# A change to a kernel

A Trainium2 kernel in raw Bass. Each change is traced through the code before it is run; then its result is given, and at the end why.

## The inputs

From the reference program:

~~~python
D_MODEL = 2048
BATCH = 1
SEQ = 256
DEPTH = 2
HEAD_DIM = 128
BLOCK = 128
A_HEADS = D_MODEL // (2 * HEAD_DIM)
DILATED_GROUPS = ((128, 1), (512, 4), (2048, 16))
B_HEADS = D_MODEL // (2 * HEAD_DIM)
MLA_Q_LORA = 512
MLA_KV_LORA = 256
MLA_NOPE = 128
MLA_ROPE = 64
MLA_V = 128
C_HEADS = D_MODEL // HEAD_DIM
PEER_HEADS = 8
PEER_N_KEYS = 128
PEER_N_EXPERTS = PEER_N_KEYS * PEER_N_KEYS
PEER_TOPK = 16
PEER_QUERY_DIM = 256
PEER_HALF = PEER_QUERY_DIM // 2
PEER_CHUNK = 128
ROPE_THETA = 10000.0
LN_EPS = 1e-5
RMS_EPS = 1e-6
NEG_INF = -1e30
DN_ALPHA = (2 * DEPTH) ** 0.25
DN_BETA = (8 * DEPTH) ** -0.25
N_EVEN = (DEPTH + 1) // 2
N_ODD = DEPTH // 2
A_QKV = 3 * A_HEADS * HEAD_DIM
EVEN_IN = A_QKV + MLA_Q_LORA + MLA_KV_LORA + MLA_ROPE
EVEN_MIX = A_HEADS * HEAD_DIM + B_HEADS * MLA_V
ODD_IN = 3 * C_HEADS * HEAD_DIM
ODD_MIX = C_HEADS * HEAD_DIM
kernel_name = "hybrid_dilated_mla_stickbreak_peer_deepnorm"
_drawn_inputs = setup_inputs
def setup_inputs(seed: int = 0) -> dict:
    key = jax.random.key(seed)
    ks = jax.random.split(key, 16)
    f32 = jnp.float32
    def nrm(k, shape, scale):
        return jax.random.normal(k, shape, f32) * scale
    return {
        "x": nrm(ks[0], (BATCH, SEQ, D_MODEL), 1.0),
        "a_w_in": nrm(ks[1], (N_EVEN, D_MODEL, EVEN_IN), D_MODEL ** -0.5),
        "b_q_norm": 1.0 + nrm(ks[2], (N_EVEN, MLA_Q_LORA), 0.01),
        "b_w_q_b": nrm(ks[3], (N_EVEN, MLA_Q_LORA, B_HEADS * (MLA_NOPE + MLA_ROPE)), MLA_Q_LORA ** -0.5),
        "b_kv_norm": 1.0 + nrm(ks[4], (N_EVEN, MLA_KV_LORA), 0.01),
        "b_w_kv_b": nrm(ks[5], (N_EVEN, MLA_KV_LORA, B_HEADS * (MLA_NOPE + MLA_V)), MLA_KV_LORA ** -0.5),
        "ab_w_out": nrm(ks[6], (N_EVEN, EVEN_MIX, D_MODEL), DN_BETA * EVEN_MIX ** -0.5),
        "c_w_in": nrm(ks[7], (N_ODD, D_MODEL, ODD_IN), D_MODEL ** -0.5),
        "c_w_out": nrm(ks[8], (N_ODD, ODD_MIX, D_MODEL), DN_BETA * ODD_MIX ** -0.5),
        "peer_w_query": nrm(ks[9], (DEPTH, D_MODEL, PEER_HEADS * PEER_QUERY_DIM), D_MODEL ** -0.5),
        "peer_sub_keys": nrm(ks[10], (DEPTH, PEER_HEADS, 2, PEER_N_KEYS, PEER_HALF), PEER_HALF ** -0.5),
        "peer_u": nrm(ks[11], (DEPTH, PEER_N_EXPERTS, D_MODEL), D_MODEL ** -0.5),
        "peer_v": nrm(ks[12], (DEPTH, PEER_N_EXPERTS, D_MODEL), DN_BETA),
        "ln_gain": 1.0 + nrm(ks[13], (DEPTH, 2, D_MODEL), 0.01),
        "ln_bias": nrm(ks[14], (DEPTH, 2, D_MODEL), 0.01),
    }
def setup_inputs(seed=0):
    import zlib
    import numpy as np
    out = dict(_drawn_inputs(seed))
    spreads = {}
    factors = {'b_q_norm': 5.438, 'b_kv_norm': 4.971}
    for name, (base, spread) in spreads.items():
        noise = np.random.default_rng([zlib.crc32(name.encode()), seed]).standard_normal(out[name].shape)
        drawn = base * np.exp(spread * noise) if base else spread * noise
        out[name] = __import__('jax').numpy.asarray(drawn.astype(out[name].dtype))
    for name, factor in factors.items():
        out[name] = (out[name] * factor).astype(out[name].dtype)
    return out
~~~

## The kernel

This version passes the check below. Parts that the changes do not touch are left out, as marked.

~~~python
from contextlib import ExitStack
import concourse.bass as bass
import concourse.mybir as mybir
import numpy as np
from concourse.alu_op_type import AluOpType as ALU
ACT = mybir.ActivationFunctionType
AX = mybir.AxisListType
F32 = mybir.dt.float32
F32R = mybir.dt.float32r
U32 = mybir.dt.uint32
P = 128
D = 2048
T = 256
TILES = T // P
KC = D // P
UNIT = 1024
STAGES = 4
HALF = UNIT // 2
SPLITS = 4
HEADS = 8
# ... lines 21 to 23 left out
Q_LORA = 512
KV_LORA = 256
ROPE = 64
# ... lines 27 to 38 left out
PICK_PARTS = 46
LATE_CHUNK = 6
LATE_CHUNKS = (P - CUT) // LATE_CHUNK
# ... lines 42 to 47 stand in the diff
class At:
    def __init__(self, c, i=None, step=0):
        self.c, self.i, self.step = c, i, step
    def plus(self, n):
        return At(self.c + n, self.i, self.step)
    def times(self, n):
        return At(self.c * n, self.i, self.step * n)
    def index(self):
        return self.c if self.i is None else self.i * self.step + self.c
    def slot(self, ring):
        return self.c % ring
    def turn(self, ring, more=0, each=1):
        c = (self.c // ring + more) * each
        return c if self.i is None else self.i * (self.step // ring * each) + c
def repeat(eng, first, last, step, body, peel=0):
    for c in range(first, first + peel):
        body(At(c))
    first += peel
    n = (last - first) // step
    if n >= 2:
        with eng.Fori(0, n) as i:
            for r in range(step):
                body(At(first + r, i, step))
        first += n * step
    for c in range(first, last):
        body(At(c))
# ... lines 74 to 76 left out
def decoder(nc, t):
    with ExitStack() as ctx:
# ... lines 79 to 81 left out
        def sem(name):
            if name not in sems:
                sems[name] = ctx.enter_context(nc.semaphore(name))
            return sems[name]
        arena = sb("arena", [P, P, T])
        xT = sb("xT", [P, KC, 2, T], F32R)
        stage = sb("stage", [P, STAGES, UNIT])
        w_hi = sb("w_hi", [P, SPLITS, HALF], F32R)
        w_lo = sb("w_lo", [P, SPLITS, HALF], F32R)
# ... lines 91 to 93 left out
        hot1 = sb("hot1", [P, 2, GROUP, P])
        hot2 = sb("hot2", [P, 2, GROUP * CUT])
        small = sb("small", [P, 224])
# ... lines 97 to 105 stand in the diff
        gate_sum = small[:, 160:176].rearrange("p (m h) -> p m h", m=2)
        gate_inv = small[:, 176:192].rearrange("p (m h) -> p m h", m=2)
        ln_eps, rms_eps = small[:, 192:193], small[:, 193:194]
        def blocks(first, count):
# ... lines 110 to 115 stand in the diff
        CQN, CKVN, QB, KN = 31, 35, 37, 49
        val_b = blocks(57, 8).rearrange("p (m d) -> p m d", m=2)
        w_qb = blocks(65, 24).rearrange("p (k n) -> p k n", k=4)
        w_kvb = blocks(89, 16).rearrange("p (k n) -> p k n", k=2)
        even_masks = blocks(105, 5)[:, 0:1152].rearrange("p (k n) -> p k n", k=3)
        trig = arena[:, 110:114, :]
        rot_a, rot_b = hot1[:, 0, 0, :], hot1[:, 0, 1, :]
# ... lines 123 to 126 left out
        rotated, rotated_b = (blocks(at, 4).rearrange("p (r n) -> p r n", r=2)
# ... lines 128 to 157 left out
        base, at = {}, 0
# ... lines 159 to 162 left out
        first_block, at = {}, 0
# ... lines 164 to 166 left out
        def n_blocks(name):
            return t[name].shape[0] // 2
        staged = [sem(f"staged{s}") for s in range(STAGES)]
        hi_ready = [sem(f"hi_ready{s}") for s in range(SPLITS)]
        lo_ready = [sem(f"lo_ready{s}") for s in range(SPLITS)]
        used = [sem(f"used{s}") for s in range(SPLITS)]
        half_ready = [sem(f"half_ready{s}") for s in range(2)]
        bank_free = [sem(f"bank_free{s}") for s in range(2)]
# ... lines 175 to 184 left out
        def _(sp):
            for name, _ in order:
                units = t[name]
                def load(a, units=units, name=name):
                    g = a.plus(base[name])
                    second = g.times(2).plus(1)
                    wait_round(sp, lo_ready[second.slot(SPLITS)],
                               second.turn(SPLITS, 1 - 2 * STAGES // SPLITS))
# ... lines 193 to 239 stand in the diff
                act.wait_ge(staged[g.slot(STAGES)], g.turn(STAGES, 1, 16))
                for q in range(2):
                    h = g.times(2).plus(q)
                    wait_round(act, used[h.slot(SPLITS)], h.turn(SPLITS))
                    nc.scalar.activation(w_hi[:, h.slot(SPLITS), :],
                                         stage[:, g.slot(STAGES), HALF * q:HALF * q + HALF],
                                         ACT.Copy).then_inc(hi_ready[h.slot(SPLITS)], 1)
            def token_splits(name, first=0, last=None):
                last = t[name].shape[0] if last is None else last
                repeat(act, base[name] + first, base[name] + last, STAGES, split_hi)
            def copy_half(name, b):
                last = b.times(4).plus(2 * base[name] + 3)
                act.wait_ge(used[last.slot(SPLITS)], last.turn(SPLITS, 1))
                k = b.plus(first_block[name])
# ... lines 254 to 266 stand in the diff
                name = f"u{layer}"
                def splits(b):
                    split_hi(b.times(2).plus(base[name]))
                    split_hi(b.times(2).plus(base[name] + 1))
                def wait_added(b):
                    k = b.plus(first_block[name])
                    act.wait_ge(bank_free[k.slot(2)], k.turn(2, 1))
# ... lines 274 to 281 left out
                def c_out(g):
# ... lines 283 to 285 left out
                    nc.scalar.activation(by_group[:, CUT:P, g.index(), :], c, ACT.Copy).then_inc(
# ... lines 287 to 358 left out
            def x_hi(k):
                for g in range(8):
                    m, q = divmod(g, 4)
# ... lines 362 to 373 stand in the diff
                act.wait_ge(bank_free[(b22 - 1) % 2], (b22 - 1) // 2 + 1)
                nc.scalar.activation(squares, blocks(CQ_AT, 6), ACT.Square).then_inc(sem("sq"), 1)
            def root_latents():
                act.wait_ge(sem("sq_ps"), 1)
                act.wait_ge(sem("eps_set"), 1)
                nc.scalar.activation(rms[:, 0, :], ps[:, 2, 0:T], ACT.Sqrt, bias=rms_eps,
                                     scale=1.0 / Q_LORA)
                nc.scalar.activation(rms[:, 1, :], ps[:, 2, T:2 * T], ACT.Sqrt, bias=rms_eps,
                                     scale=1.0 / KV_LORA).then_inc(sem("rms_std"), 1)
            def latent_out(n):
# ... lines 384 to 389 left out
                nc.scalar.activation(dst, ps[:, n % 2, :], ACT.Copy).then_inc(sem("mla_out"), 1)
# ... lines 391 to 423 left out
            def stick_log(h):
# ... lines 425 to 427 left out
                nc.scalar.activation(z_log[:, h % 2, :], z_exp[:, h % 2, :], ACT.Ln,
                                     bias=1.0).then_inc(sem("log_ready"), 1)
            def stick_att(h):
# ... lines 431 to 433 left out
                nc.scalar.activation(att[:, h % 2, :], ps[:, 4 + h % 2, 0:384], ACT.Exp).then_inc(
                    sem("att_ready"), 1)
            def scores_out(layer):
                for n in range(8):
                    act.wait_ge(sem(f"score_ps{layer}"), n + 1)
                    nc.scalar.activation(
                        scores[:, 4 * n:4 * n + 4, :].rearrange("p s n -> p (s n)"),
                        ps[:, 2 + n % 2, :], ACT.Copy).then_inc(sem(f"scores{layer}"), 1)
            def values(layer):
# ... lines 443 to 446 left out
                def row(b, more=True):
                    split_hi(b.times(2).plus(base[name]))
                    split_hi(b.times(2).plus(base[name] + 1))
                    if more:
                        h_hi(b.plus(1))
                for s in range(2):
                    act.wait_ge(group_out[s], GROUPS * (layer + 1))
                    act.wait_ge(half_free[s], (P - CUT) // 2 * (layer + 1))
                h_hi(At(0))
# ... lines 456 to 461 stand in the diff
            square_latents()
            token_splits("even_v", 4, 8)
# ... lines 464 to 471 left out
            for k in range(SOFT_STEPS):
                if k < 7:
                    latent_out(2 * k)
                    latent_out(2 * k + 1)
# ... lines 476 to 489 stand in the diff
                    token_splits("odd_v")
                    for n in range(8):
# ... lines 492 to 497 left out
                    for k in range(STICK_STEPS):
                        for part, h in beside(k, ((stick_abs, 1), (stick_exp, 2), (stick_log, 3),
# ... lines 500 to 506 stand in the diff
            count = [0]
            def settle(ins):
                count[0] += 1
                ins.then_inc(sem("dve_steps"), 1)
                dve.wait_ge(sem("dve_steps"), count[0])
            def split_lo(g):
                for q in range(2):
                    h = g.times(2).plus(q)
                    dve.wait_ge(hi_ready[h.slot(SPLITS)], h.turn(SPLITS, 1))
                    nc.vector.tensor_tensor(w_lo[:, h.slot(SPLITS), :],
                                            stage[:, g.slot(STAGES), HALF * q:HALF * q + HALF],
                                            w_hi[:, h.slot(SPLITS), :].bitcast(F32),
                                            ALU.subtract).then_inc(lo_ready[h.slot(SPLITS)], 1)
            def token_splits(name, first=0, last=None):
                last = t[name].shape[0] if last is None else last
                repeat(dve, base[name] + first, base[name] + last, STAGES, split_lo)
            def add_up(name, b, dest):
                k = b.plus(first_block[name])
                dve.wait_ge(half_ready[k.slot(2)], k.turn(2, 1))
                nc.vector.tensor_tensor(arena[:, b.plus(dest).index(), :], ps[:, k.slot(2), 0:T],
                                        half_sum[:, k.slot(2), :], ALU.add).then_inc(
# ... lines 528 to 591 stand in the diff
                    nc.vector.scalar_tensor_tensor(
                        out=arena[:, CQN + j, :], in0=arena[:, CQ_AT + j, :],
                        scalar=q_gain[:, j:j + 1], in1=rms[:, 0, :], op0=ALU.mult, op1=ALU.mult)
                for j in range(2):
                    last = nc.vector.scalar_tensor_tensor(
                        out=arena[:, CKVN + j, :], in0=arena[:, CKV_AT + j, :],
                        scalar=kv_gain[:, j:j + 1], in1=rms[:, 1, :], op0=ALU.mult, op1=ALU.mult)
                last.then_inc(sem("latents"), 1)
            def rotate(n, at, count, which):
# ... lines 601 to 607 stand in the diff
                    y, ps[:, n % 2, 0:count * T].rearrange("p (b t) -> p b t", b=count), sin,
                    ALU.mult)
                settle(nc.vector.tensor_tensor(x, x, cos, ALU.mult))
                nc.vector.tensor_tensor(x, x, y, ALU.add).then_inc(sem("roped"), 1)
# ... lines 612 to 735 left out
                def splits(b):
                    split_lo(b.times(2).plus(base[name]))
                    split_lo(b.times(2).plus(base[name] + 1))
# ... lines 739 to 815 left out
            def values(layer):
                name = f"v{layer}"
                def h_lo(b):
                    dve.wait_ge(sem(f"h_hi{layer}"), b.turn(1, 1))
                    nc.vector.tensor_tensor(xT[:, b.slot(2), 1, :], arena[:, b.index(), :],
                                            xT[:, b.slot(2), 0, :].bitcast(F32),
                                            ALU.subtract).then_inc(sem(f"h_lo{layer}"), 1)
                def row(b, more=True):
                    split_lo(b.times(2).plus(base[name]))
                    split_lo(b.times(2).plus(base[name] + 1))
                    if more:
                        h_lo(b.plus(1))
                h_lo(At(0))
                repeat(dve, 0, P - 2, 2, row)
                row(At(P - 2))
# ... lines 831 to 848 stand in the diff
                if k == 7:
# ... lines 850 to 865 stand in the diff
                    q = blocks(OQ_AT, 16)
                    nc.vector.tensor_scalar(q, q, A_SCALE, None, ALU.mult).then_inc(
                        sem("q_scaled"), 1)
                    token_splits("odd_v")
                    dve.wait_ge(sem("odd_in"), 16)
                    for k in range(STICK_STEPS):
                        for part, h in beside(k, ((stick_max, 2), (stick_rest, 4), (head_lo1, 8)),
# ... lines 873 to 902 stand in the diff
                    lo = w_lo[:, h.slot(SPLITS), :].rearrange("p (k n) -> p k n", k=4)
                    for c in range(4):
                        kc = 4 * q + c
                        both = xT[:, kc, :, :].rearrange("p s t -> p (s t)")
                        if kc < KC - 1:
                            mm(bank, hi[:, c, :], both, kc == 0, False)
                            last = mm(bank[:, 0:T], lo[:, c, :], xT[:, kc, 0, :], False, False)
                        else:
# ... lines 911 to 919 stand in the diff
                    pe.wait_ge(lo_ready[h.slot(SPLITS)], h.turn(SPLITS, 1))
                    hi, lo = w_hi[:, h.slot(SPLITS), :], w_lo[:, h.slot(SPLITS), :]
                    for m in range(2):
                        xh, xl = (lhs[:, s, m * P:(m + 1) * P] for s in range(2))
                        out = ps[:, banks[m] + c, :]
                        mm(out, xh, hi, start, False)
# ... lines 926 to 947 stand in the diff
                    mm(ps[:, 2, 0:T], ones, squares[:, T * k:T * k + T], k == 0, k == 3)
                for k in range(2):
                    last = mm(ps[:, 2, T:2 * T], ones, squares[:, T * (4 + k):T * (5 + k)], k == 0,
                              k == 1)
                last.then_inc(sem("sq_ps"), 1)
            def latent_product(n):
# ... lines 954 to 960 stand in the diff
                    w, kc, at = (w_qb, 4, CQN) if n < 6 else (w_kvb, 2, CKVN)
                    for j in range(2):
# ... lines 963 to 966 left out
                else:
                    m, c = divmod(n - 10, 2)
                    for k in range(2):
                        last = mm(bank, arena[:, CKVN + k, m * P:(m + 1) * P],
# ... lines 971 to 990 stand in the diff
                    pe.wait_ge(sem("max_ready"), h - 1)
                if h < HEADS:
                    parts = [(arena[:, Q_AT + h, :], arena[:, K_AT + h, :])]
                else:
                    j = h - HEADS
                    half = slice(ROPE * (j % 2), ROPE * (j % 2) + ROPE)
# ... lines 997 to 1012 left out
            def head(layer, h, weights, ready, val, col):
                pe.wait_ge(sem(ready), h + 1)
# ... lines 1015 to 1056 left out
            def experts(layer):
# ... lines 1058 to 1067 left out
                def group(late, g):
                    k = group_at(layer, late, g)
                    wait_round(pe, group_out[k.slot(2)], k.turn(2))
                    pe.wait_ge(hots_ready[k.slot(2)], k.turn(2, 1))
# ... lines 1072 to 1089 left out
                turn_picks()
                one(At(PICK_PARTS + 1))
                repeat(pe, 0, GROUPS // 4, 1, building, peel=1)
# ... lines 1093 to 1103 stand in the diff
                row(At(0), start=True)
# ... lines 1105 to 1114 stand in the diff
                if k < 7:
                    latent_product(2 * k)
                    latent_product(2 * k + 1)
                if k == 0:
                    pe.wait_ge(sem("va_out"), 1)
                if k == 7:
                    pe.wait_ge(sem("mla_out"), 14)
# ... lines 1122 to 1147 stand in the diff
                    pe.wait_ge(sem("vc_out"), 1)
                    pe.wait_ge(sem("q_scaled"), 1)
                    pe.wait_ge(sem("odd_in"), 16)
                    for k in range(STICK_STEPS):
                        for part, h in beside(k, ((stick_z, 0), (stick_suffix, 5), (head_odd, 7)),
# ... lines 1153 to 1162 stand in the diff
        w.reshape(2, 8, P, n, P).transpose(3, 0, 2, 1, 4).reshape(2 * n, P, UNIT))
def token_units(w):
    n = w.shape[1] // UNIT
# ... lines 1166 to 1183 left out
    trig = np.stack([*angles(64), *angles(32)], 1)
    q, k = np.arange(T)[:, None], np.arange(T)[None, :]
    back = q - k
    count = (((back >= 0) & (back <= 128)).astype(np.float32) + ((back >= 0) & (back % 4 == 0))
             + ((back >= 0) & (back % 16 == 0)))
# ... lines 1189 to 1244 left out
~~~

## The check

Each version is built for the chip and then run in the instruction-level simulator with its race detector on. The run must end, and the outputs must be finite and agree with the reference within bounds. A version can fail by a data race, a semaphore race, a deadlock, NaN or inf, wrong values, a read of memory that it has not written, or a refusal by the build. The simulator fills memory that was never written with NaN and refuses most reads of bytes that still belong to an earlier tile.

## Change 1, to the kernel above

~~~diff
--- before.py
+++ after.py
@@ -42,6 +42,8 @@
 LATE_GROUPS = GROUPS // LATE_CHUNKS
 BESIDE = (0, 1, 2, 3, 4, 6, 8)
 WIDE = 64
+TURN_BANKS = 6
+ROPE_FROM = 4
 SOFT_STEPS = 2 * HEADS + 8
 STICK_STEPS = C_HEADS + 9
 Z_BANKS = (2, 3, 0, 1)
@@ -97,9 +99,8 @@
         ps = ctx.enter_context(nc.psum_tensor("ps", [P, 8, 512], F32))
         ident, ones, iota = (const[:, k, :] for k in range(3))
         q_gain, kv_gain = small[:, 0:4], small[:, 4:6]
-        mean_var = small[:, 8:12].rearrange("p (m k) -> p m k", m=2)
-        rstd = small[:, 12:14]
-        bn = small[:, 16:64].rearrange("p (m c k) -> p m c k", m=2, c=4)
+        neg_mean, total, var_sum, rstd = (small[:, at:at + 2] for at in (8, 10, 12, 14))
+        sums = small[:, 16:24].rearrange("p (m c) -> p m c", m=2)
         neg_max = small[:, 64:96].rearrange("p (h m) -> p h m", m=2)
         row_sum = small[:, 96:128].rearrange("p (h m) -> p h m", m=2)
         inv_sum = small[:, 128:160].rearrange("p (h m) -> p h m", m=2)
@@ -110,6 +111,8 @@
             return arena[:, first:first + count, :].rearrange("p b t -> p (b t)")
         residual = blocks(0, 16).rearrange("p (m d) -> p m d", m=2)
         gain, bias = blocks(16, 8), blocks(24, 8)
+        scaled = blocks(32, 16).rearrange("p (m d) -> p m d", m=2)
+        centred, deviation = blocks(80, 8), blocks(88, 8)
         RAW, Q_AT, K_AT, CQ_AT, CKV_AT, KR_AT = 0, 0, 8, 16, 20, 22
         val_a = blocks(23, 8).rearrange("p (m d) -> p m d", m=2)
         x_first = blocks(31, 16).rearrange("p (m d) -> p m d", m=2)
@@ -193,47 +196,65 @@
                     sp.dma_start(stage[:, g.slot(STAGES), :], units[a.index()]).then_inc(
                         staged[g.slot(STAGES)], 16)
                 repeat(sp, 0, units.shape[0], STAGES, load, peel=0 if base[name] else STAGES)
+            for n in range(4):
+                m, c = divmod(n, 2)
+                half = slice(UNIT * c, UNIT * c + UNIT)
+                sp.wait_ge(sem("ln_out3"), 2 * n + 2)
+                sp.dma_start(t["out"][m * P:(m + 1) * P, half], residual[:, m, half]).then_inc(
+                    sem("out_done"), 16)
+            sp.wait_ge(sem("out_done"), 4 * 16)
         @block.gpsimd
         def _(pool):
             def get(dst, src, s):
                 pool.dma_start(dst, src).then_inc(sem(s), 16)
-            for m in range(2):
-                get(x_first[:, m, :], t["x"][m * P:(m + 1) * P, :], f"x_in{m}")
-                if m == 0:
+            for n in range(4):
+                m, c = divmod(n, 2)
+                half = slice(UNIT * c, UNIT * c + UNIT)
+                get(x_first[:, m, half], t["x"][m * P:(m + 1) * P, half], f"x_in{n}")
+                if n == 0:
                     get(const[:, :, :], t["const"], "const_in")
-            pool.wait_ge(bank_free[0], 2)
+            pool.wait_ge(bank_free[0], 1)
             get(hot1[:, 0, 0:2, :], t["rotations"], "rot_in")
             get(trig, t["trig"], "rot_in")
+            for k in range(4):
+                pool.wait_ge(bank_free[0], 2 + k)
+                get(w_qb[:, k, :], t["w_qb"][:, k, :], "mla_in")
+            for k in range(2):
+                pool.wait_ge(bank_free[0], 6 + k)
+                get(w_kvb[:, k, :], t["w_kvb"][:, k, :], "mla_in")
+            pool.wait_ge(bank_free[0], 8)
             get(q_gain, t["q_gain"], "mla_in")
             get(kv_gain, t["kv_gain"], "mla_in")
-            get(w_qb, t["w_qb"], "mla_in")
-            get(w_kvb, t["w_kvb"], "mla_in")
             get(even_masks, t["even_masks"], "mla_in")
             def norm_in(k, source):
                 get(residual, source, f"ln_in{k}")
                 get(gain, t["ln_gain"][k].partition_broadcast(P), f"ln_in{k}")
                 get(bias, t["ln_bias"][k].partition_broadcast(P), f"ln_in{k}")
+            def scale(k):
+                for c in range(4):
+                    part = slice(512 * c, 512 * c + 512)
+                    pool.wait_ge(sem(f"ln_centred{k}"), c + 1)
+                    nc.gpsimd.tensor_tensor(scaled[:, 0, part], centred[:, part], gain[:, part],
+                                            ALU.mult).then_inc(sem(f"ln_scaled{k}"), 1)
             def keep(k):
-                pool.wait_ge(sem(f"ln_done{k}"), 1)
+                pool.wait_ge(sem(f"ln_out{k}"), 8)
                 get(t["kept"][k].rearrange("(m p) d -> p m d", p=P), residual, f"kept{k}")
                 pool.wait_ge(sem(f"kept{k}"), 16)
             pool.wait_ge(sem("heads_lo0"), 16)
             norm_in(0, t["x"].rearrange("(m p) d -> p m d", p=P))
             get(keys_t, t["keys_t"][0], "keys_in0")
             for layer in range(2):
+                scale(2 * layer)
                 keep(2 * layer)
                 pool.wait_ge(sem(f"h_lo{layer}"), 33)
                 norm_in(2 * layer + 1, t["kept"][2 * layer].rearrange("(m p) d -> p m d", p=P))
+                scale(2 * layer + 1)
                 if layer == 0:
                     keep(1)
-                    pool.wait_ge(sem("pe_v_done0"), 1)
                     get(odd_consts[:, 0:640], t["odd_consts"], "odd_in")
                     pool.wait_ge(sem("heads_lo1"), 16)
                     norm_in(2, t["kept"][1].rearrange("(m p) d -> p m d", p=P))
                     get(keys_t, t["keys_t"][1], "keys_in1")
-            pool.wait_ge(sem("ln_done3"), 1)
-            get(t["out"].rearrange("(m p) d -> p m d", p=P), residual, "out_done")
-            pool.wait_ge(sem("out_done"), 16)
         @block.scalar
         def _(act):
             def split_hi(g):
@@ -254,13 +275,10 @@
                 nc.scalar.activation(half_sum[:, k.slot(2), :], ps[:, k.slot(2), T:2 * T],
                                      ACT.Copy).then_inc(half_ready[k.slot(2)], 1)
             def feature(name):
-                def splits(b):
+                def step(b):
                     split_hi(b.times(2).plus(base[name]))
                     split_hi(b.times(2).plus(base[name] + 1))
-                def step(b):
-                    splits(b)
                     copy_half(name, b.plus(-1))
-                splits(At(0))
                 repeat(act, 1, n_blocks(name), 2, step)
                 copy_half(name, At(n_blocks(name) - 1))
             def experts(layer):
@@ -362,12 +380,28 @@
                     act.wait_ge(sem(f"xt_ps{k}"), g + 1)
                     nc.scalar.activation(
                         xT[:, 4 * q:4 * q + 4, 0, m * P:(m + 1) * P],
-                        ps[:, 2 + g % 2, :].rearrange("p (c t) -> p c t", c=4),
+                        ps[:, 2 + g % TURN_BANKS, :].rearrange("p (c t) -> p c t", c=4),
                         ACT.Copy).then_inc(sem(f"xt_hi{k}"), 1)
-            def ln_std(k):
-                act.wait_ge(sem(f"ln_stats{k}"), 1)
-                nc.scalar.activation(rstd, mean_var[:, :, 1], ACT.Sqrt, bias=ln_eps).then_inc(
-                    sem(f"ln_std{k}"), 1)
+            def ln_std(k, following=None):
+                nc.scalar.preload_act_table(ACT.Sqrt)
+                act.wait_ge(sem("eps_set"), 1)
+                for m in range(2):
+                    act.wait_ge(sem(f"ln_mean{k}"), m + 1)
+                    for c in range(4 if m == 0 else 0):
+                        part = slice(512 * c, 512 * c + 512)
+                        nc.scalar.activation(centred[:, part], residual[:, 0, part], ACT.Identity,
+                                             bias=neg_mean[:, 0:1]).then_inc(
+                                                 sem(f"ln_centred{k}"), 1)
+                    nc.scalar.activation(deviation, residual[:, m, :], ACT.Square,
+                                         bias=neg_mean[:, m:m + 1],
+                                         accum_out=var_sum[:, m:m + 1]).then_inc(
+                                             sem(f"ln_var{k}"), 1)
+                    act.wait_ge(sem(f"ln_var{k}"), m + 1)
+                    nc.scalar.activation(rstd[:, m:m + 1], var_sum[:, m:m + 1], ACT.Sqrt,
+                                         scale=1.0 / D, bias=ln_eps).then_inc(
+                                             sem(f"ln_std{k}"), 1)
+                    if following:
+                        split_hi(At(base[following] + m))
             def square_latents():
                 b22 = first_block["even_in"] + n_blocks("even_in") - 1
                 act.wait_ge(bank_free[b22 % 2], b22 // 2 + 1)
@@ -456,6 +490,8 @@
                 repeat(act, 0, P - 2, 2, row)
                 row(At(P - 2))
                 row(At(P - 1), False)
+            split_hi(At(0))
+            split_hi(At(1))
             x_hi(0)
             feature("even_in")
             token_splits("even_v", 0, 4)
@@ -476,14 +512,14 @@
                 for part, h in beside(k, ((soft_exp, 2), (probs_out, 5), (head_hi0, 7)), 2 * HEADS):
                     part(h)
             token_splits("even_out")
-            ln_std(0)
+            ln_std(0, "query0")
             x_hi(1)
             for layer in range(2):
                 feature(f"query{layer}")
                 scores_out(layer)
                 experts(layer)
                 values(layer)
-                ln_std(2 * layer + 1)
+                ln_std(2 * layer + 1, "odd_in" if layer == 0 else None)
                 if layer == 0:
                     x_hi(2)
                     feature("odd_in")
@@ -500,7 +536,7 @@
                                                    (stick_att, 6), (head_hi1, 8)), C_HEADS):
                             part(h)
                     token_splits("odd_out")
-                    ln_std(2)
+                    ln_std(2, "query1")
                     x_hi(3)
         @block.vector
         def _(dve):
@@ -528,64 +564,102 @@
                                             bank_free[k.slot(2)], 1)
             def feature(name, dest):
                 n = n_blocks(name)
-                def splits(b):
+                def step(b):
                     split_lo(b.times(2).plus(base[name]))
                     split_lo(b.times(2).plus(base[name] + 1))
-                def step(b):
-                    splits(b)
                     add_up(name, b.plus(-1), dest)
-                splits(At(0))
                 repeat(dve, 1, n, 2, step)
                 add_up(name, At(n - 1), dest)
+            def mixer_in():
+                name = "even_in"
+                def step(b):
+                    split_lo(b.times(2).plus(base[name]))
+                    split_lo(b.times(2).plus(base[name] + 1))
+                    add_up(name, b.plus(-1), RAW)
+                def step_rotate(b):
+                    split_lo(b.times(2).plus(base[name]))
+                    split_lo(b.times(2).plus(base[name] + 1))
+                    n = b.plus(-ROPE_FROM - 1)
+                    x = arena[:, bass.ds(n.index(), 2), :]
+                    cos, sin = (trig[:, k, :].unsqueeze(1).to_broadcast([P, 2, T])
+                                for k in range(2))
+                    y = rotated[:, 0, :].rearrange("p (b t) -> p b t", b=2)
+                    dve.wait_ge(sem("rot_ps"), n.turn(2, 1))
+                    nc.vector.tensor_tensor(
+                        y, ps[:, 2, :].rearrange("p (b t) -> p b t", b=2), sin, ALU.mult)
+                    nc.vector.tensor_tensor(x, x, cos, ALU.mult).then_inc(sem("rope_parts"), 1)
+                    dve.wait_ge(sem("rope_parts"), n.turn(2, 1))
+                    nc.vector.tensor_tensor(x, x, y, ALU.add)
+                    add_up(name, b.plus(-1), RAW)
+                def turn(n):
+                    step_rotate(n.times(2).plus(ROPE_FROM + 1))
+                    step(n.times(2).plus(ROPE_FROM + 2))
+                for b in range(1, ROPE_FROM + 1):
+                    step(At(b))
+                dve.wait_ge(sem("rot_in"), 32)
+                repeat(dve, 0, HEADS, 1, turn)
+                for b in range(ROPE_FROM + 2 * HEADS + 1, n_blocks(name)):
+                    step(At(b))
+                add_up(name, At(n_blocks(name) - 1), RAW)
             def all_added(name):
                 for b in (n_blocks(name) - 2, n_blocks(name) - 1):
                     k = At(b + first_block[name])
                     dve.wait_ge(bank_free[k.slot(2)], k.turn(2, 1))
-            def x_lo(k):
-                for g in range(8):
-                    m, q = divmod(g, 4)
-                    dve.wait_ge(sem(f"xt_hi{k}"), g + 1)
-                    nc.vector.tensor_tensor(
-                        xT[:, 4 * q:4 * q + 4, 1, m * P:(m + 1) * P],
-                        ps[:, 2 + g % 2, :].rearrange("p (c t) -> p c t", c=4),
-                        xT[:, 4 * q:4 * q + 4, 0, m * P:(m + 1) * P].bitcast(F32),
-                        ALU.subtract).then_inc(sem(f"xt_lo{k}"), 1)
-            def layer_norm(k):
+            def x_lo(k, g):
+                m, q = divmod(g, 4)
+                dve.wait_ge(sem(f"xt_hi{k}"), g + 1)
+                nc.vector.tensor_tensor(
+                    xT[:, 4 * q:4 * q + 4, 1, m * P:(m + 1) * P],
+                    ps[:, 2 + g % TURN_BANKS, :].rearrange("p (c t) -> p c t", c=4),
+                    xT[:, 4 * q:4 * q + 4, 0, m * P:(m + 1) * P].bitcast(F32),
+                    ALU.subtract).then_inc(sem(f"xt_lo{k}"), 1)
+            def normed(k, m, c):
+                part = slice(512 * c, 512 * c + 512)
+                if m == 0:
+                    dve.wait_ge(sem(f"ln_scaled{k}"), c + 1)
+                nc.vector.scalar_tensor_tensor(
+                    out=residual[:, m, part], in0=scaled[:, m, part], scalar=rstd[:, m:m + 1],
+                    in1=bias[:, part], op0=ALU.mult, op1=ALU.add).then_inc(sem(f"ln_out{k}"), 1)
+            def layer_norm(k, following=None):
                 dve.wait_ge(sem(f"ln_in{k}"), 48)
-                dve.wait_ge(sem(f"y_ps{k}"), 8)
                 for m in range(2):
+                    dve.wait_ge(sem(f"y_ps{k}"), m + 1)
                     for c in range(4):
                         part = residual[:, m, 512 * c:512 * c + 512]
                         last = nc.vector.scalar_tensor_tensor(
                             out=part, in0=part, scalar=ALPHA, in1=ps[:, 4 * m + c, :],
-                            op0=ALU.mult, op1=ALU.add)
-                settle(last)
-                for m in range(2):
-                    for c in range(4):
-                        last = nc.vector.bn_stats(bn[:, m, c, :],
-                                                  residual[:, m, 512 * c:512 * c + 512])
-                settle(last)
-                for m in range(2):
-                    last = nc.vector.bn_aggr(mean_var[:, m, :],
-                                             bn[:, m, :, :].rearrange("p c k -> p (c k)"))
-                last.then_inc(sem(f"ln_stats{k}"), 1)
-                dve.wait_ge(sem(f"ln_std{k}"), 1)
-                settle(nc.vector.reciprocal(rstd, rstd))
-                for m in range(2):
-                    last = nc.vector.tensor_scalar(residual[:, m, :], residual[:, m, :],
-                                                   mean_var[:, m, 0:1], rstd[:, m:m + 1],
-                                                   ALU.subtract, ALU.mult)
-                settle(last)
-                for m in range(2):
-                    last = nc.vector.tensor_tensor(residual[:, m, :], residual[:, m, :], gain,
-                                                   ALU.mult)
-                settle(last)
-                for m in range(2):
-                    last = nc.vector.tensor_tensor(residual[:, m, :], residual[:, m, :], bias,
-                                                   ALU.add)
-                last.then_inc(sem(f"ln_done{k}"), 1)
+                            op0=ALU.mult, op1=ALU.add, accum_out=sums[:, m, c:c + 1])
+                    settle(last)
+                    settle(nc.vector.tensor_reduce(total[:, m:m + 1], sums[:, m, :], AX.X,
+                                                   ALU.add))
+                    nc.vector.tensor_scalar(neg_mean[:, m:m + 1], total[:, m:m + 1], -1.0 / D,
+                                            None, ALU.mult).then_inc(sem(f"ln_mean{k}"), 1)
+                dve.wait_ge(sem(f"ln_mean{k}"), 2)
+                settle(nc.vector.scalar_tensor_tensor(
+                    out=scaled[:, 1, :], in0=residual[:, 1, :], scalar=neg_mean[:, 1:2], in1=gain,
+                    op0=ALU.add, op1=ALU.mult))
+                def inverse(m):
+                    dve.wait_ge(sem(f"ln_std{k}"), m + 1)
+                    settle(nc.vector.reciprocal(rstd[:, m:m + 1], rstd[:, m:m + 1]))
+                inverse(0)
+                for c in range(4):
+                    normed(k, 0, c)
+                if following:
+                    x_lo(k + 1, 0)
+                    x_lo(k + 1, 1)
+                inverse(1)
+                for c in range(4):
+                    normed(k, 1, c)
+                    if following and c < 3:
+                        x_lo(k + 1, 2 + c)
+                if following:
+                    split_lo(At(base[following]))
+                    x_lo(k + 1, 5)
+                    split_lo(At(base[following] + 1))
+                    x_lo(k + 1, 6)
+                    x_lo(k + 1, 7)
             def latent():
-                dve.wait_ge(sem("mla_in"), 16 * 5)
+                dve.wait_ge(sem("mla_in"), 16 * 9)
                 dve.wait_ge(sem("rms_std"), 1)
                 settle(nc.vector.reciprocal(rms, rms))
                 for j in range(4):
@@ -601,7 +675,7 @@
                 x = arena[:, at:at + count, :]
                 cos, sin = (trig[:, 2 * which + k, :].unsqueeze(1).to_broadcast([P, count, T])
                             for k in range(2))
-                y = (rotated if n < 9 else rotated_b)[:, n % 2, 0:count * T].rearrange(
+                y = (rotated if n == HEADS else rotated_b)[:, n % 2, 0:count * T].rearrange(
                     "p (b t) -> p b t", b=count)
                 dve.wait_ge(sem("rot_ps"), n + 1)
                 nc.vector.tensor_tensor(
@@ -831,18 +905,17 @@
                 row(At(P - 1), False)
             nc.vector.memset(ln_eps, LN_EPS)
             nc.vector.memset(rms_eps, RMS_EPS).then_inc(sem("eps_set"), 1)
-            x_lo(0)
-            feature("even_in", RAW)
-            token_splits("even_v", 0, 4)
+            for g in range(8):
+                x_lo(0, g)
+                if g in (3, 5):
+                    split_lo(At(g // 4))
+            mixer_in()
             all_added("even_in")
-            dve.wait_ge(sem("rot_in"), 32)
-            for n in range(8):
-                token_splits("even_v", 4 + n, 5 + n)
-                rotate(n, Q_AT + 2 * n, 2, 0)
-                if n == 5:
-                    latent()
+            token_splits("even_v", 0, 8)
+            rotate(HEADS, KR_AT, 1, 1)
+            token_splits("even_v", 8, 12)
+            latent()
             token_splits("even_v", 12, KC)
-            rotate(8, KR_AT, 1, 1)
             for k in range(SOFT_STEPS):
                 for part, h in beside(k, ((soft_max, 1), (soft_norm, 3), (head_lo0, 7)), 2 * HEADS):
                     part(h)
@@ -850,16 +923,14 @@
                     for n in range(2):
                         rotate(9 + n, QB + 8 + 2 * n, 2, 1)
             token_splits("even_out")
-            layer_norm(0)
-            x_lo(1)
+            layer_norm(0, "query0")
             for layer in range(2):
                 feature(f"query{layer}", QT_AT)
                 dve.wait_ge(sem(f"kept{2 * layer}"), 16)
                 experts(layer)
                 values(layer)
-                layer_norm(2 * layer + 1)
+                layer_norm(2 * layer + 1, "odd_in" if layer == 0 else None)
                 if layer == 0:
-                    x_lo(2)
                     dve.wait_ge(sem("kept1"), 16)
                     feature("odd_in", OQ_AT)
                     all_added("odd_in")
@@ -873,30 +944,32 @@
                                                C_HEADS):
                             part(h)
                     token_splits("odd_out")
-                    layer_norm(2)
-                    x_lo(3)
+                    layer_norm(2, "query1")
         @block.tensor
         def _(pe):
             def mm(out, lhs, rhs, start, stop):
                 return nc.tensor.matmul(out, lhs, rhs, start=start, stop=stop)
-            def turn_x(k, source, landed=None):
+            def turn_x(k, source, ready):
                 for g in range(8):
                     m, q = divmod(g, 4)
-                    if landed and q == 0:
-                        pe.wait_ge(sem(landed[m]), 16)
-                    if g >= 2:
-                        pe.wait_ge(sem(f"xt_lo{k}"), g - 1)
+                    if k:
+                        pe.wait_ge(sem(ready), g + 1)
+                    elif g % 2 == 0:
+                        pe.wait_ge(sem(f"{ready}{g // 2}"), 16)
+                    if g >= TURN_BANKS:
+                        pe.wait_ge(sem(f"xt_lo{k}"), g - TURN_BANKS + 1)
                     for c in range(4):
                         last = nc.tensor.transpose(
-                            ps[:, 2 + g % 2, P * c:P * c + P],
+                            ps[:, 2 + g % TURN_BANKS, P * c:P * c + P],
                             source[:, m, (4 * q + c) * P:(4 * q + c + 1) * P], ident)
                     last.then_inc(sem(f"xt_ps{k}"), 1)
-                pe.wait_ge(sem(f"xt_lo{k}"), 8)
-            def feature_block(name, b):
+            def feature_block(name, b, x=None):
                 k = b.plus(first_block[name])
                 bank = ps[:, k.slot(2), :]
                 wait_round(pe, bank_free[k.slot(2)], k.turn(2))
                 for q in range(4):
+                    if x is not None:
+                        pe.wait_ge(sem(f"xt_lo{x}"), 5 + q)
                     h = b.times(4).plus(2 * base[name] + q)
                     pe.wait_ge(lo_ready[h.slot(SPLITS)], h.turn(SPLITS, 1))
                     hi = w_hi[:, h.slot(SPLITS), :].rearrange("p (k n) -> p k n", k=4)
@@ -911,9 +984,24 @@
                             mm(bank[:, 0:T], lo[:, c, :], xT[:, kc, 0, :], False, False)
                             last = mm(bank, hi[:, c, :], both, False, True)
                     last.then_inc(used[h.slot(SPLITS)], 1)
-            def feature(name):
-                repeat(pe, 0, n_blocks(name), 2, lambda b: feature_block(name, b),
-                       peel=0 if first_block[name] else 2)
+            def feature(name, x):
+                feature_block(name, At(0), x)
+                repeat(pe, 1, n_blocks(name), 2, lambda b: feature_block(name, b))
+            def mixer_in():
+                def turn(n):
+                    here = n.times(2)
+                    feature_block("even_in", here.plus(ROPE_FROM))
+                    mm(ps[:, 2, :], rot_a,
+                       arena[:, bass.ds(here.index(), 2), :].rearrange("p b t -> p (b t)"),
+                       True, True).then_inc(sem("rot_ps"), 1)
+                    feature_block("even_in", here.plus(ROPE_FROM + 1))
+                feature_block("even_in", At(0), 0)
+                for b in range(1, ROPE_FROM):
+                    feature_block("even_in", At(b))
+                pe.wait_ge(sem("rot_in"), 32)
+                repeat(pe, 0, HEADS, 1, turn)
+                for b in range(ROPE_FROM + 2 * HEADS, n_blocks("even_in")):
+                    feature_block("even_in", At(b))
             def token_unit(g, lhs, banks, start, stop):
                 for c in range(2):
                     h = g.times(2).plus(c)
@@ -926,22 +1014,40 @@
                         mm(out, xh, lo, False, False)
                         last = mm(out, xl, hi, False, stop)
                     last.then_inc(used[h.slot(SPLITS)], 1)
-            def token(name, halves, first_bank, between=None):
-                for kc in range(KC):
+            def last_row(gs, lhs, banks, done):
+                for m in range(2):
+                    for q in range(4):
+                        h = gs[q // 2].times(2).plus(q % 2)
+                        pe.wait_ge(lo_ready[h.slot(SPLITS)], h.turn(SPLITS, 1))
+                        hi, lo = w_hi[:, h.slot(SPLITS), :], w_lo[:, h.slot(SPLITS), :]
+                        xh, xl = (lhs[:, s, m * P:(m + 1) * P] for s in range(2))
+                        out = ps[:, banks[m] + q, :]
+                        mm(out, xh, hi, False, False)
+                        mm(out, xh, lo, False, False)
+                        last = mm(out, xl, hi, False, True)
+                        if m == 1:
+                            last.then_inc(used[h.slot(SPLITS)], 1)
+                    if m == 0:
+                        last.then_inc(sem(done), 1)
+            def token(name, halves, first_bank, between=None, done=None):
+                for kc in range(KC - 1 if done else KC):
                     if between:
                         between(kc)
                     for half in range(halves):
                         g = At(base[name] + halves * kc + half)
                         banks = [first_bank + 2 * halves * m + 2 * half for m in range(2)]
                         token_unit(g, xT[:, kc, :, :], banks, kc == 0, kc == KC - 1)
+                if done:
+                    last_row([At(base[name] + 2 * (KC - 1) + half) for half in range(2)],
+                             xT[:, KC - 1, :, :], [0, 4], done)
             def all_read(name):
                 end = first_block[name] + n_blocks(name)
                 for s in range(2):
                     pe.wait_ge(bank_free[s], (end - s + 1) // 2)
-            def token_done(name, done, n=1):
+            def token_done(name, done):
                 h = At(2 * (base[name] + t[name].shape[0]) - 1)
                 pe.wait_ge(used[h.slot(SPLITS)], h.turn(SPLITS, 1))
-                pe.sem_inc(sem(done), n)
+                pe.sem_inc(sem(done), 1)
             def sum_squares():
                 pe.wait_ge(sem("sq"), 1)
                 for k in range(4):
@@ -954,7 +1060,7 @@
                 if n >= 2:
                     pe.wait_ge(sem("mla_out"), n - 1)
                 else:
-                    pe.wait_ge(sem("roped"), 9)
+                    pe.wait_ge(sem("roped"), 1)
                     pe.wait_ge(sem("latents"), 1)
                 bank = ps[:, n % 2, :]
                 if n < 10:
@@ -971,20 +1077,14 @@
                                   w_kvb[:, k, 1024 + 512 * c:1536 + 512 * c], k == 0, k == 1)
                 last.then_inc(sem("mla_ps"), 1)
             def rotate(n, at, count, rot):
-                if n >= 2:
-                    pe.wait_ge(sem("roped"), n - 1)
                 mm(ps[:, n % 2, 0:count * T], rot, blocks(at, count), True, True).then_inc(
                     sem("rot_ps"), 1)
             def beside_values(kc):
-                if kc == 5:
+                if kc == 7:
                     all_read("even_in")
-                    pe.wait_ge(sem("rot_in"), 32)
-                if 5 <= kc < 13:
-                    rotate(kc - 5, Q_AT + 2 * (kc - 5), 2, rot_a)
-                if kc == 7:
+                    rotate(HEADS, KR_AT, 1, rot_b)
+                if kc == 8:
                     sum_squares()
-                if kc == 13:
-                    rotate(8, KR_AT, 1, rot_b)
             def logits(h):
                 bank = ps[:, 2 + h % 2, :]
                 if h >= 2:
@@ -1093,11 +1193,11 @@
                 repeat(pe, 0, LATE_CHUNKS, 1, late)
             def values(layer):
                 name = f"v{layer}"
-                def row(b, start=False, stop=False):
+                def row(b, start=False):
                     pe.wait_ge(sem(f"h_lo{layer}"), b.turn(1, 1))
                     for half in range(2):
                         token_unit(b.times(2).plus(base[name] + half), xT[:, b.slot(2), :, :],
-                                   [2 * half, 4 + 2 * half], start, stop)
+                                   [2 * half, 4 + 2 * half], start, False)
                 all_read(f"u{layer}")
                 for s in range(2):
                     pe.wait_ge(group_out[s], GROUPS * (layer + 1))
@@ -1105,10 +1205,12 @@
                 row(At(1))
                 repeat(pe, 2, P - 2, 2, row)
                 row(At(P - 2))
-                row(At(P - 1), stop=True)
+                pe.wait_ge(sem(f"h_lo{layer}"), P)
+                last_row([At(base[name] + 2 * (P - 1) + half) for half in range(2)],
+                         xT[:, (P - 1) % 2, :, :], [0, 4], f"y_ps{2 * layer + 1}")
             pe.wait_ge(sem("const_in"), 16)
-            turn_x(0, x_first, ("x_in0", "x_in1"))
-            feature("even_in")
+            turn_x(0, x_first, "x_in")
+            mixer_in()
             token("even_v", 1, 4, beside_values)
             token_done("even_v", "va_ps")
             for k in range(SOFT_STEPS):
@@ -1122,26 +1224,23 @@
                     for n in range(2):
                         rotate(9 + n, QB + 8 + 2 * n, 2, rot_b)
                 if k == 8:
-                    pe.wait_ge(sem("roped"), 11)
+                    pe.wait_ge(sem("roped"), 3)
                 for part, h in beside(k, ((logits, 0), (turn_probs, 4), (head_even, 6)), 2 * HEADS):
                     part(h)
             pe.wait_ge(sem("heads_lo0"), 16)
-            token("even_out", 2, 0)
-            token_done("even_out", "y_ps0", 8)
-            pe.wait_ge(sem("ln_done0"), 1)
-            turn_x(1, residual)
+            token("even_out", 2, 0, done="y_ps0")
+            token_done("even_out", "y_ps0")
+            turn_x(1, residual, "ln_out0")
             for layer in range(2):
-                feature(f"query{layer}")
+                feature(f"query{layer}", 2 * layer + 1)
                 all_read(f"query{layer}")
                 score(layer)
                 experts(layer)
                 values(layer)
-                token_done(f"v{layer}", f"y_ps{2 * layer + 1}", 8)
+                token_done(f"v{layer}", f"y_ps{2 * layer + 1}")
                 if layer == 0:
-                    pe.sem_inc(sem("pe_v_done0"), 1)
-                    pe.wait_ge(sem("ln_done1"), 1)
-                    turn_x(2, residual)
-                    feature("odd_in")
+                    turn_x(2, residual, "ln_out1")
+                    feature("odd_in", 2)
                     all_read("odd_in")
                     token("odd_v", 2, 0)
                     token_done("odd_v", "vc_ps")
@@ -1153,10 +1252,9 @@
                                                C_HEADS):
                             part(h)
                     pe.wait_ge(sem("heads_lo1"), 16)
-                    token("odd_out", 2, 0)
-                    token_done("odd_out", "y_ps2", 8)
-                    pe.wait_ge(sem("ln_done2"), 1)
-                    turn_x(3, residual)
+                    token("odd_out", 2, 0, done="y_ps2")
+                    token_done("odd_out", "y_ps2")
+                    turn_x(3, residual, "ln_out2")
 def feature_units(w):
     n = w.shape[1] // P
     return np.ascontiguousarray(
~~~

### Trace

1. Hunks in order.
- Constants `TURN_BANKS`, `ROPE_FROM`.
- Columns 8 to 23 of `small` are recut.
- `scaled` takes arena 32 to 47, `centred` 80 to 87, `deviation` 88 to 95.
- SP stores the output in four parts on `ln_out3`.
- Pool loads x on `x_in0..3`, the MLA weights in pieces, and gains `scale(k)`; `pe_v_done0` goes.
- Act: `feature` loses its first splits, which move to the start and into `ln_std`; `x_hi` rotates over six banks.
- Vector: `mixer_in` rotates inside `even_in`; `layer_norm` is rebuilt and carries `x_lo` and `split_lo`.
- PE: `turn_x`, `feature_block(x)`, `mixer_in` and `last_row` change; `roped` waits become 1 and 3.

2. Input turn. Does each transpose wait for its chunk? Chunk n holds m = n//2 and half n%2. Group g waits `x_in{g//2}`: g=0,2,4,6 give n=0..3, which match. Banks are 2,3,4,5,6,7,2,3. Group 6 reuses bank 2 and waits `xt_lo` >= 1; group 7 waits 2. `x_lo` follows `xt_hi`, so both readers of the bank are done.

3. The removed final wait for `xt_lo` 8. `feature_block(.., x)` at q reads chunks 4q..4q+3 of both m, hence groups q and 4+q, and it waits `5 + q`. At q=3 that is 8. Every later block, the rotation bank 2 and token banks 4 to 7 come after it.

4. First splits. Act does units 0 and 1 before `x_hi(0)`; Vector does `split_lo(At(3//4))` and `At(5//4)`, units 0 and 1. Both `feature` loops start at block 1, so nothing is split twice. The four halves fill slots 0 to 3.

5. `mixer_in` counts. There are 23 blocks (0..22), since RoPE's KR block is 22. PE does 0, 1..3, then 4+2n and 5+2n for n=0..7 (to 19), then 20..22. Vector does 1..4, then 5..20, then 21, 22 and the last add. All agree. `At(5,i,2).plus(-5)` gives index 2i and `turn(2,1)` = i+1, matching one `rot_ps` per turn.

6. Are arena blocks 2n and 2n+1 added before PE reads them? Block 4+2n waits `bank_free[0]` >= n+2, so block 2n+2 is added. Block 2n+3, issued earlier, waited `bank_free[1]` >= n+1, so block 2n+1 is added. At n=7, block 18 waits 9 and block 17 waits 8, so blocks 14 and 15 are there.

7. Is bank 2 free for rotation n+1? Block 2n+6 waits `bank_free[0]` >= n+3, which needs the add of block 2n+4. Vector issues that add after rotation n's read of bank 2, and its queue is FIFO. The final add of x and y waits `rope_parts` n+1, closing the same-engine read after write that the Trainium skill's Vector page warns about. The in-place write over x follows PE's read through `rot_ps`.

8. Could this loop deadlock? Vector at block 2n+5 waits for rotation n, issued after PE block 2n+4. PE needs only block 2n+2's add there, already done. Block 2n+6 needs the add of 2n+4, which follows the rotation. No cycle.

9. Later rotation. `rot_ps` is 8 after the loop; `rotate(HEADS)` makes 9 and Vector waits n+1 = 9. `roped` becomes 1 there and 3 after n=9,10, matching PE's 1 and 3. PE issues rotation 8 at kc=7 after `all_read`; Vector has split units 0..7 first. Of the splits, the sum of squares at kc=8 needs only those units; it also waits for Act's `sq`. Act's lines 464 to 471, after its splits, are left out. `mla_in` gets 4+2+3 = 9 DMAs, 144, as waited.

10. `last_row`. q=0..3 maps to gs[q//2], slots 0..3, banks 0..3 for m=0 and 4..7 for m=1, the same as the old `token_unit`. Each half increments `used` once, on m=1. Only 15 rows precede it in `token`; `start` was set at kc=0. In `values`, slot 127%2 = 1 and `h_lo` 128 match. Vector reads banks 0..3 while PE writes 4..7, so no bank conflict. `y_ps` goes to 1, then `token_done` waits the last `used` and makes 2.

11. Layer norm values. Sums, total and -total/D are each settled or signalled before use. Act squares (x - mean), accumulates, waits `ln_var` m+1, and takes the root of var/D + eps. The result is (x-mean)·gain·rstd + bias, the right formula. The accumulator on `scalar_tensor_tensor` is taken as the row sum; the Trainium skill does not say which reduction it uses. The Vector page does describe an accumulator output as completing with the op.

12. Races in it. `normed(k,0,c)` overwrites residual m=0 after `ln_std` 1, which follows Act's centred and square reads, and after `ln_scaled` c+1. m=1 waits `ln_std` 2. Pool reads `gain` after `ln_centred`, downstream of Vector's `ln_in` 48. Act's second `deviation` write follows the `ln_var` wait.

13. Arena lifetimes. At LN 1 and 3 `h_lo` 128 means every expert block is read; `deviation` and `scaled` come after. At LN 0, `w_qb` and `w_kvb` are dead. Where `keys_t`, `rotated`, `squares` and `odd_consts` lie is in omitted lines, so overlap with 32..47 or 80..95 cannot be decided. `odd_consts` still follows all value matmuls, because `keep(1)` needs `ln_out1` 8.

14. Interleaved order. Vector waits `x_lo(0)` before `inverse(1)`. Act reaches `x_hi` after both `ln_std` halves, needing among others `ln_mean` 2, already sent, and `used` from PE's last row. PE's group 0 needs `ln_out` 1. Group 6 needs `ln_out` 7 and `xt_lo` 1. `x_lo(4)` comes before `normed(1,3)` and needs group 4, so `ln_out` 5, already given. `split_lo(base)` and `split_lo(base + 1)` have hi from `ln_std`. No cycle. Banks 2..7 were all read by Vector before the first `ln_out`.

15. Stores. SP waits 2n+2 of `ln_out3`: 2, 4, 6, 8 cover the right halves. `keep` waits 8. The scaled product on Pool touches SBUF only.

16. No fault is found in the printed lines. The riskiest new access is PE's rotation matmul into bank 2 over freshly added blocks, closed by the `wait_round` on `bank_free` in the block before it. The remaining doubt is the unseen arena map and the accumulator's reduction. The forecast is a pass.

Verdict before the run: it passes the check (chance of passing: 77 in 100).

### Result

The version passed the check.

## Why change 1 passed

A near version was refused by the build:

~~~text
ValueError: I-643: Engine Pool is invalid for TensorScalarPtr instruction. Must be DVE. A scalar_tensor_tensor runs only on the Vector engine (DVE), and the compiler refuses the program. Use nc.vector.scalar_tensor_tensor
  line 1330, in kernel: decoder(nc, t)
  line 206, in decoder: @block.gpsimd
  line 250, in _: scale(2 * layer)
  line 238, in scale: nc.gpsimd.scalar_tensor_tensor(
~~~

From that version to this one (the hunks that bear on the fault; 6 others are left out):

~~~diff
--- before.py
+++ after.py
@@ -113,5 +113,5 @@
         gain, bias = blocks(16, 8), blocks(24, 8)
         scaled = blocks(32, 16).rearrange("p (m d) -> p m d", m=2)
-        deviation = blocks(80, 16).rearrange("p (m d) -> p m d", m=2)
+        centred, deviation = blocks(80, 8), blocks(88, 8)
         RAW, Q_AT, K_AT, CQ_AT, CKV_AT, KR_AT = 0, 0, 8, 16, 20, 22
         val_a = blocks(23, 8).rearrange("p (m d) -> p m d", m=2)
@@ -232,12 +232,9 @@
                 get(bias, t["ln_bias"][k].partition_broadcast(P), f"ln_in{k}")
             def scale(k):
-                for m in range(2):
-                    pool.wait_ge(sem(f"ln_mean{k}"), m + 1)
-                    for c in range(4):
-                        part = slice(512 * c, 512 * c + 512)
-                        nc.gpsimd.scalar_tensor_tensor(
-                            out=scaled[:, m, part], in0=residual[:, m, part],
-                            scalar=neg_mean[:, m:m + 1], in1=gain[:, part], op0=ALU.add,
-                            op1=ALU.mult).then_inc(sem(f"ln_scaled{k}"), 1)
+                for c in range(4):
+                    part = slice(512 * c, 512 * c + 512)
+                    pool.wait_ge(sem(f"ln_centred{k}"), c + 1)
+                    nc.gpsimd.tensor_tensor(scaled[:, 0, part], centred[:, part], gain[:, part],
+                                            ALU.mult).then_inc(sem(f"ln_scaled{k}"), 1)
             def keep(k):
                 pool.wait_ge(sem(f"ln_out{k}"), 8)
@@ -391,5 +388,10 @@
                 for m in range(2):
                     act.wait_ge(sem(f"ln_mean{k}"), m + 1)
-                    nc.scalar.activation(deviation[:, m, :], residual[:, m, :], ACT.Square,
+                    for c in range(4 if m == 0 else 0):
+                        part = slice(512 * c, 512 * c + 512)
+                        nc.scalar.activation(centred[:, part], residual[:, 0, part], ACT.Identity,
+                                             bias=neg_mean[:, 0:1]).then_inc(
+                                                 sem(f"ln_centred{k}"), 1)
+                    nc.scalar.activation(deviation, residual[:, m, :], ACT.Square,
                                          bias=neg_mean[:, m:m + 1],
                                          accum_out=var_sum[:, m:m + 1]).then_inc(
@@ -614,5 +616,6 @@
             def normed(k, m, c):
                 part = slice(512 * c, 512 * c + 512)
-                dve.wait_ge(sem(f"ln_scaled{k}"), 4 * m + c + 1)
+                if m == 0:
+                    dve.wait_ge(sem(f"ln_scaled{k}"), c + 1)
                 nc.vector.scalar_tensor_tensor(
                     out=residual[:, m, part], in0=scaled[:, m, part], scalar=rstd[:, m:m + 1],
@@ -632,4 +635,8 @@
                     nc.vector.tensor_scalar(neg_mean[:, m:m + 1], total[:, m:m + 1], -1.0 / D,
                                             None, ALU.mult).then_inc(sem(f"ln_mean{k}"), 1)
+                dve.wait_ge(sem(f"ln_mean{k}"), 2)
+                settle(nc.vector.scalar_tensor_tensor(
+                    out=scaled[:, 1, :], in0=residual[:, 1, :], scalar=neg_mean[:, 1:2], in1=gain,
+                    op0=ALU.add, op1=ALU.mult))
                 def inverse(m):
                     dve.wait_ge(sem(f"ln_std{k}"), m + 1)
~~~

The easiest place to break is the m=0 half of the layer norm, which this change hands partly to Pool. The deciding rule comes from the build message: `scalar_tensor_tensor` runs only on the Vector engine. The near version had Pool compute (residual + neg_mean) * gain with `nc.gpsimd.scalar_tensor_tensor(`, and the build refused it, so no simulation of it ran.

The passing version splits that operation. Act writes `centred[:, part]` with `ACT.Identity` and `bias=neg_mean[:, 0:1]`. Pool then does only `nc.gpsimd.tensor_tensor(scaled[:, 0, part], centred[:, part], gain[:, part]`, a two-input product wholly in SBUF, and the Trainium skill's GPSIMD page describes `tensor_tensor` on that engine. The m=1 half keeps the fused form on `nc.vector`.

The handoffs are counted. Pool waits `ln_centred` at c + 1, and Vector waits `ln_scaled` at c + 1 only for m == 0. For m == 1, Vector's own write of `scaled[:, 1, :]` is closed by `settle`. `centred` takes arena blocks 80 to 87 and `deviation` 88 to 95, so they do not overlap each other. Residual m=0 is overwritten only after `ln_std` reaches 1, which follows Act's reads of it.

On a chip. No chip run of this version is shown, and a pass in the simulator leaves that open.

The trace in hindsight. The forecast was right. Steps 12 and 14 did most to support it, by closing the layer norm's handoffs and its interleaved order. Step 15 tested the Pool product only for its memory ("touches SBUF only"), never whether Pool may run that instruction, which is the rule the near version broke.

Step 11 is false where it says the Vector page describes "an accumulator output as completing with the op": that page counts such an op as two instructions, the main one and an accumulator read. The result settles that step's doubt about the row sum and, for the simulator, step 13's doubt about arena overlap. Steps 9 and 13 left parts open on omitted lines, and step 16 leaned on `wait_round`, whose body is not printed.

To carry over. When vector work is moved to Pool, check each instruction form against what that engine accepts, as well as its memory. If a fused op is split across engines, count the new handoff semaphores chunk by chunk for each half.
